# Move the low-part split of three latent-projection weight blocks from the vector engine to GpSimd, with a new semaphore, and issue the first block's split earlier

A Trainium2 kernel in raw Bass, reviewed for correctness before it was run.

## The reference

~~~python
import jax, jax.numpy as jnp
from jax import lax
import numpy as np
D_MODEL = 1024
BATCH = 1
SEQ = 512
DEPTH = 2
DEC_BATCH = 1
DEC_SEQ = 64
PAST_LEN = 512
CHUNK = 64
CONV_WIDTH = 3
D_CONV = D_MODEL
N_HEADS = 8
QK_NOPE = 128
QK_ROPE = 64
QK_DIM = QK_NOPE + QK_ROPE
V_DIM = D_MODEL // N_HEADS
Q_LORA = 384
KV_LORA = 256
D_FF = 4 * D_MODEL
ROPE_THETA = 10000.0
EPS = 1e-6
Q_BLOCK = 128
SM_SCALE = QK_DIM ** -0.5
NEG_INF = -1e30
OFF_C = D_CONV
OFF_X = 2 * D_CONV
OFF_Q = 3 * D_CONV
OFF_KV = OFF_Q + Q_LORA
OFF_PE = OFF_KV + KV_LORA
OFF_GA = OFF_PE + QK_ROPE
OFF_GB = OFF_GA + D_MODEL
D_IN = OFF_GB + D_MODEL
kernel_name = "hybrid_shortconv_mla_stream_step"
def rmsnorm(x, g):
    xf = x.astype(jnp.float32)
    y = xf * lax.rsqrt(jnp.mean(xf * xf, axis=-1, keepdims=True) + EPS)
    return (y * g.astype(jnp.float32)).astype(x.dtype)
def rope_tables(pos):
    inv = ROPE_THETA ** (-jnp.arange(0, QK_ROPE, 2, dtype=jnp.float32) / QK_ROPE)
    ang = pos.astype(jnp.float32)[:, None] * inv[None, :]
    return jnp.cos(ang), jnp.sin(ang)
def apply_rope(x, cos, sin):
    if x.ndim == 4:
        cos, sin = cos[:, None, :], sin[:, None, :]
    xf = x.astype(jnp.float32)
    x1, x2 = jnp.split(xf, 2, axis=-1)
    out = jnp.concatenate([x1 * cos - x2 * sin, x2 * cos + x1 * sin], axis=-1)
    return out.astype(x.dtype)
def short_conv(u, buf, w):
    L = u.shape[1]
    full = jnp.concatenate([buf, u], axis=1)
    y = sum(w[k][None, None, :] * full[:, k:k + L] for k in range(CONV_WIDTH))
    return y, full[:, -(CONV_WIDTH - 1):]
def mla_attention(q_nope, q_pe, q_pos, ckv, kpe, k_pos, w_uk, w_uv):
    B, Lq = q_nope.shape[0], q_nope.shape[1]
    k_nope = jnp.einsum('bkc,chd->bkhd', ckv, w_uk.reshape(KV_LORA, N_HEADS, QK_NOPE))
    v = jnp.einsum('bkc,chd->bkhd', ckv, w_uv.reshape(KV_LORA, N_HEADS, V_DIM))
    k_chunk = k_pos // CHUNK
    qb = min(Q_BLOCK, Lq)
    nb = Lq // qb
    qn_b = jnp.moveaxis(q_nope.reshape(B, nb, qb, N_HEADS, QK_NOPE), 1, 0)
    qp_b = jnp.moveaxis(q_pe.reshape(B, nb, qb, N_HEADS, QK_ROPE), 1, 0)
    qpos_b = q_pos.reshape(nb, qb)
    def block(args):
        qn, qp, qpos = args
        s = (jnp.einsum('bqhd,bkhd->bhqk', qn, k_nope)
             + jnp.einsum('bqhr,bkr->bhqk', qp, kpe)).astype(jnp.float32) * SM_SCALE
        mask = k_chunk[None, :] <= (qpos // CHUNK)[:, None]
        s = jnp.where(mask[None, None], s, NEG_INF)
        p = jax.nn.softmax(s, axis=-1).astype(v.dtype)
        return jnp.einsum('bhqk,bkhd->bqhd', p, v)
    out = lax.map(block, (qn_b, qp_b, qpos_b))
    return jnp.moveaxis(out, 0, 1).reshape(B, Lq, N_HEADS * V_DIM)
def layer(x, pos, conv_buf, past_ckv, past_kpe, past_pos,
          w_in, conv_w, w_uq, w_uk, w_uv, w_o, w1, w2,
          g_pre_mix, g_post_mix, g_pre_ffn, g_post_ffn, g_q, g_kv):
    B, L, _ = x.shape
    h = rmsnorm(x, g_pre_mix)
    z = h @ w_in
    b_g, c_g, xin, cq, ckv_raw, kpe_raw, ga, gb = jnp.split(
        z, [OFF_C, OFF_X, OFF_Q, OFF_KV, OFF_PE, OFF_GA, OFF_GB], axis=-1)
    yc, new_buf = short_conv(c_g * xin, conv_buf, conv_w)
    y_a = b_g * yc
    cos, sin = rope_tables(pos)
    q = (rmsnorm(cq, g_q) @ w_uq).reshape(B, L, N_HEADS, QK_DIM)
    q_nope, q_pe = q[..., :QK_NOPE], apply_rope(q[..., QK_NOPE:], cos, sin)
    ckv_new = rmsnorm(ckv_raw, g_kv)
    kpe_new = apply_rope(kpe_raw, cos, sin)
    if past_ckv is None:
        ckv_all, kpe_all, k_pos = ckv_new, kpe_new, pos
    else:
        ckv_all = jnp.concatenate([past_ckv, ckv_new], axis=1)
        kpe_all = jnp.concatenate([past_kpe, kpe_new], axis=1)
        k_pos = jnp.concatenate([past_pos, pos])
    y_b = mla_attention(q_nope, q_pe, pos, ckv_all, kpe_all, k_pos, w_uk, w_uv)
    merged = jax.nn.sigmoid(ga) * y_a + jax.nn.sigmoid(gb) * y_b
    x = x + rmsnorm(merged @ w_o, g_post_mix)
    f = jnp.square(jax.nn.relu(rmsnorm(x, g_pre_ffn) @ w1)) @ w2
    x = x + rmsnorm(f, g_post_ffn)
    return x, new_buf, ckv_new, kpe_new
def setup_inputs(seed: int = 0) -> dict:
    key = jax.random.key(seed)
    ks = jax.random.split(key, 24)
    f32 = jnp.float32
    def nrm(k, shape, scale):
        return jax.random.normal(k, shape, f32) * scale
    def gain(k, n):
        return 1.0 + 0.05 * jax.random.normal(k, (DEPTH, n), f32)
    return {
        "x_prompt": nrm(ks[0], (BATCH, SEQ, D_MODEL), 1.0),
        "x_sample": nrm(ks[1], (DEC_BATCH, DEC_SEQ, D_MODEL), 1.0),
        "cache_ckv": nrm(ks[2], (DEPTH, DEC_BATCH, PAST_LEN, KV_LORA), 1.0),
        "cache_kpe": nrm(ks[3], (DEPTH, DEC_BATCH, PAST_LEN, QK_ROPE), 1.0),
        "state_conv": nrm(ks[4], (DEPTH, DEC_BATCH, CONV_WIDTH - 1, D_CONV), 1.0),
        "w_in": nrm(ks[5], (DEPTH, D_MODEL, D_IN), D_MODEL ** -0.5),
        "conv_w": nrm(ks[6], (DEPTH, CONV_WIDTH, D_CONV), CONV_WIDTH ** -0.5),
        "w_uq": nrm(ks[7], (DEPTH, Q_LORA, N_HEADS * QK_DIM), Q_LORA ** -0.5),
        "w_uk": nrm(ks[8], (DEPTH, KV_LORA, N_HEADS * QK_NOPE), KV_LORA ** -0.5),
        "w_uv": nrm(ks[9], (DEPTH, KV_LORA, N_HEADS * V_DIM), KV_LORA ** -0.5),
        "w_o": nrm(ks[10], (DEPTH, D_MODEL, D_MODEL), D_MODEL ** -0.5),
        "w1": nrm(ks[11], (DEPTH, D_MODEL, D_FF), D_MODEL ** -0.5),
        "w2": nrm(ks[12], (DEPTH, D_FF, D_MODEL), D_FF ** -0.5),
        "g_pre_mix": gain(ks[13], D_MODEL),
        "g_post_mix": gain(ks[14], D_MODEL),
        "g_pre_ffn": gain(ks[15], D_MODEL),
        "g_post_ffn": gain(ks[16], D_MODEL),
        "g_q": gain(ks[17], Q_LORA),
        "g_kv": gain(ks[18], KV_LORA),
    }
def reference(x_prompt, x_sample, cache_ckv, cache_kpe, state_conv,
              w_in, conv_w, w_uq, w_uk, w_uv, w_o, w1, w2,
              g_pre_mix, g_post_mix, g_pre_ffn, g_post_ffn, g_q, g_kv):
    B, S, _ = x_prompt.shape
    P = cache_ckv.shape[2]
    Ls = x_sample.shape[1]
    pos_p = jnp.arange(S, dtype=jnp.int32)
    past_pos = jnp.arange(P, dtype=jnp.int32)
    pos_s = P + jnp.arange(Ls, dtype=jnp.int32)
    zero_buf = jnp.zeros((B, CONV_WIDTH - 1, D_CONV), x_prompt.dtype)
    xp, xs = x_prompt, x_sample
    ckv_p, kpe_p, conv_p, ckv_s, kpe_s, conv_s = [], [], [], [], [], []
    for l in range(DEPTH):
        wl = (w_in[l], conv_w[l], w_uq[l], w_uk[l], w_uv[l], w_o[l], w1[l], w2[l],
              g_pre_mix[l], g_post_mix[l], g_pre_ffn[l], g_post_ffn[l], g_q[l], g_kv[l])
        xp, bp, cp, kp = layer(xp, pos_p, zero_buf, None, None, None, *wl)
        xs, bs, cs, ksm = layer(xs, pos_s, state_conv[l], cache_ckv[l], cache_kpe[l],
                                past_pos, *wl)
        ckv_p.append(cp); kpe_p.append(kp); conv_p.append(bp)
        ckv_s.append(cs); kpe_s.append(ksm); conv_s.append(bs)
    return (xp, xs,
            jnp.stack(ckv_p), jnp.stack(kpe_p), jnp.stack(conv_p),
            jnp.stack(ckv_s), jnp.stack(kpe_s), jnp.stack(conv_s))
_drawn_inputs = setup_inputs
def setup_inputs(seed=0):
    import zlib
    import numpy as np
    out = dict(_drawn_inputs(seed))
    spreads = {}
    factors = {'g_q': 8.0}
    for name, (base, spread) in spreads.items():
        noise = np.random.default_rng([zlib.crc32(name.encode()), seed]).standard_normal(out[name].shape)
        drawn = base * np.exp(spread * noise) if base else spread * noise
        out[name] = __import__('jax').numpy.asarray(drawn.astype(out[name].dtype))
    for name, factor in factors.items():
        out[name] = (out[name] * factor).astype(out[name].dtype)
    return out
~~~

## The kernel before

This version passed the check below.

Parts that the change does not touch are left out, as marked.

~~~python
from contextlib import ExitStack
import numpy as np
import concourse.bass as bass
from concourse import mybir
F32 = mybir.dt.float32
F32R = mybir.dt.float32r
ALU = mybir.AluOpType
ACT = mybir.ActivationFunctionType
AXX = mybir.AxisListType.X
P = 128
D = 1024
DEPTH = 2
NP_, NS_ = 512, 64
NT = NP_ + NS_
NH = 288
PAST = 512
HEADS = 8
QL, KL = 384, 256
NOPE, ROPE = 128, 64
QK = NOPE + ROPE
DFF = 4 * D
CH = 64
EPS = 1e-6
SCALE = float(QK) ** -0.5
NEG = -1e30
KC = D // P
QC, CC = QL // P, KL // P
KT = NP_ // P
GROUPS = DFF // 512
N_P1, N_HEAD, N_WO, N_GRP = 6, 5, 8, 4
NB = N_P1 + N_HEAD * HEADS + N_WO + 2 * N_GRP * GROUPS
SLOT_P1 = [4, 1, 2, 3, 0, 4]
SLOT_HD = [1, 2, 3, 0, 4]
SLOT_WO = [1, 2, 3, 0, 4, 5, 6, 7]
SLOT_W1 = [1, 2, 3, 0]
SLOT_W2 = [4, 5, 6, 7]
SLOT_USES = [19, 19, 19, 19, 18, 8, 8, 8]
def n_head(h, i):
    return N_P1 + N_HEAD * h + i
def n_wo(m):
    return N_P1 + N_HEAD * HEADS + m
def n_w1(g, j):
    return n_wo(8) + j if g == 0 else n_wo(8) + 8 * g - 4 + j
def n_w2(g, j):
    return n_wo(8) + 8 + 8 * g + j if g < GROUPS - 1 else NB - 4 + j
def use_p1(b):
    return 2 if b == 5 else 1
def use_hd(h, i):
    return h + (3 if SLOT_HD[i] == 4 else 2)
def use_wo(m):
    s = SLOT_WO[m]
    return 11 if s == 4 else 10 if s < 4 else 1
def use_w1(g, j):
    return g + 11
def use_w2(g, j):
    return g + (12 if SLOT_W2[j] == 4 else 2)
RING = 184
POST_SUM_B = 0
P1_A, P1_B = [1, 3, 4, 5, 11, 15], [6, 8, 9, 10, 13, 17]
PRE_SUM = [2, 7]
P1_SUM = [12, 14, 16, 18]
# ... lines 62 to 65 left out
WO_A = [R3 + m for m in range(8)]
WO_SUM_A = R3 + 8
WO_B = [R3 + m for m in range(9, 17)]
FF_SUM_A = R3 + 17
FF_A = [R3 + m for m in (18, 20, 21, 22)]
WO_SUM_B = R3 + 19
FF_SUM_B = R3 + 24
FF_B = [R3 + m for m in (23, 25, 26, 27)]
# ... lines 74 to 76 left out
POST_SUM_A, NEXT_SUM_B = RING - 1, RING
assert r_w1(GROUPS - 1, 1, 3) == RING - 2
G_PRE, G_POST, G_FF, G_FPOST, G_Q, G_KV, G_CONV = 0, 8, 16, 24, 32, 35, 37
NG = 37 + 24
SWE, SWO = 1536, 1152
UQ, UK, UV, UKT, UPE = 0, 384, 640, 896, 1152
PO = [0, 128, 384, 768]
PTO = [0, 512, 896, 1152]
PCOLS = sum(P * (t + 1) for t in range(KT))
C_ID, C_ONE, C_EPS, C_GAIN = 0, P, 2 * P, 2 * P + 1 + NG
C_STATE = C_GAIN + (DEPTH + 1) * NG
N_CONST = C_STATE + DEPTH * KC * 2
OWN_1, OWN_PAIR, OWN_3, OWN_4 = 14, 30, 20, 17
OWN_L = OWN_1 + (HEADS // 2) * OWN_PAIR + OWN_3 + OWN_4
def bank(idx):
    return idx % 4
class Plan:
    def __init__(self, nc, ctx):
        self.nc = nc
        self.memory()
        self.ring = ctx.enter_context(nc.psum_tensor("ring", [P, 4, 512], F32))
        self.att = ctx.enter_context(nc.psum_tensor("att", [P, 4 * 512], F32))
        def semaphore(name):
            return ctx.enter_context(nc.semaphore(name))
        self.consts_landed = semaphore("consts_landed")
        self.x_landed0 = semaphore("x_landed0")
        self.x_landed1 = semaphore("x_landed1")
        self.x_landed2 = semaphore("x_landed2")
        self.x_landed3 = semaphore("x_landed3")
        self.x_landed4 = semaphore("x_landed4")
        self.x_landed5 = semaphore("x_landed5")
        self.x_landed6 = semaphore("x_landed6")
        self.x_landed7 = semaphore("x_landed7")
        self.tables_landed = semaphore("tables_landed")
        self.small_landed = semaphore("small_landed")
        self.cache_landed = semaphore("cache_landed")
        self.nat_landed = semaphore("nat_landed")
        self.slot0 = semaphore("slot0")
        self.slot1 = semaphore("slot1")
        self.slot2 = semaphore("slot2")
        self.slot3 = semaphore("slot3")
        self.slot4 = semaphore("slot4")
        self.slot5 = semaphore("slot5")
        self.slot6 = semaphore("slot6")
        self.slot7 = semaphore("slot7")
        self.weights_hi = semaphore("weights_hi")
        self.weights_lo = semaphore("weights_lo")
        self.small_hi = semaphore("small_hi")
        self.small_lo = semaphore("small_lo")
        self.ring_full = semaphore("ring_full")
        self.ring_free = semaphore("ring_free")
        self.w2_full = semaphore("w2_full")
        self.w2_free = semaphore("w2_free")
        self.squared = semaphore("squared")
        self.summed = semaphore("summed")
        self.rooted = semaphore("rooted")
        self.x_hi = semaphore("x_hi")
        self.x_lo = semaphore("x_lo")
        self.x_new = semaphore("x_new")
        self.latent_f = semaphore("latent_f")
        self.latent_hi = semaphore("latent_hi")
        self.latent_lo = semaphore("latent_lo")
        self.rope_swapped = semaphore("rope_swapped")
        self.rope_sum = semaphore("rope_sum")
        self.rope_hi = semaphore("rope_hi")
        self.rope_lo = semaphore("rope_lo")
        self.sample_kept = semaphore("sample_kept")
        self.projected = semaphore("projected")
        self.proj_hi = semaphore("proj_hi")
        self.proj_lo = semaphore("proj_lo")
        self.absorbed = semaphore("absorbed")
        self.abs_hi = semaphore("abs_hi")
        self.abs_lo = semaphore("abs_lo")
        self.pe_sample = semaphore("pe_sample")
        self.scored = semaphore("scored")
        self.row_max = semaphore("row_max")
        self.exped = semaphore("exped")
        self.normed = semaphore("normed")
        self.turned = semaphore("turned")
        self.turned_hi = semaphore("turned_hi")
        self.turned_lo = semaphore("turned_lo")
        self.pv_made = semaphore("pv_made")
        self.pv_read = semaphore("pv_read")
        self.gated = semaphore("gated")
        self.conv_first = semaphore("conv_first")
        self.merged = semaphore("merged")
        self.cache_hi = semaphore("cache_hi")
        self.cache_lo = semaphore("cache_lo")
        self.new_turned = semaphore("new_turned")
        self.s_scored = semaphore("s_scored")
        self.s_max = semaphore("s_max")
        self.s_exped = semaphore("s_exped")
        self.s_normed = semaphore("s_normed")
        self.s_turned = semaphore("s_turned")
        self.s_thi = semaphore("s_thi")
        self.s_tlo = semaphore("s_tlo")
        self.s_context = semaphore("s_context")
        self.s_chi = semaphore("s_chi")
        self.s_clo = semaphore("s_clo")
        self.s_valued = semaphore("s_valued")
        self.s_merged = semaphore("s_merged")
        self.f_made = semaphore("f_made")
        self.f_hi = semaphore("f_hi")
        self.f_lo = semaphore("f_lo")
        self.latents_stored = semaphore("latents_stored")
        self.conv_stored = semaphore("conv_stored")
        self.x_stored = semaphore("x_stored")
        self.dve_own = semaphore("dve_own")
        self.waits_apart = semaphore("waits_apart")
# ... lines 186 to 188 left out
    def memory(self):
# ... lines 190 to 192 left out
        def put(name, shape, dt=F32):
# ... lines 194 to 197 left out
            return self.nc.alloc_sbuf_tensor_at(name, shape, dt, offset=at)
        def split(name, shape, raw=False):
            hi = put(name + "_hi", shape, F32R)
            at = mark[0]
# ... lines 202 to 274 left out
        assert mark[0] <= slots
    def slot(self, s):
        if s < 5:
            return self.wh[:, s, :], self.wl[:, s, :], self.wraw[:, s, :]
# ... lines 279 to 295 left out
X_NXB, X_WOA, X_WOB, X_WOS, X_FFA, X_FFB, X_NXA = 0, 8, 16, 24, 28, 36, 44
# ... lines 297 to 300 left out
MIX_O = [(1, 0), (0, 0), (0, 1), (1, 1), (0, 2), (0, 3), (1, 2), (0, 4), (0, 5), (1, 3), (0, 6), (0, 7),
# ... lines 302 to 332 left out
def loads(nc, block, pl, x_in, consts, tables, blocks, small, uv, cache_t, cache_n, cache_pe, x_out):
    @block.sync
    def _(sp):
        def slot_load(L, n, s):
            sp.dma_start(pl.slot(s)[2], blocks[L * NB + n]).then_inc(pl.slots[s], 16)
        sp.dma_start(pl.consts[:, :], consts).then_inc(pl.consts_landed, 16)
        for i in range(4):
# ... lines 340 to 343 left out
        with sp.Fori(0, DEPTH) as L:
# ... lines 345 to 351 left out
            sp.dma_start(pl.sin[:, :], tables[1]).then_inc(pl.tables_landed, 16)
            sp.wait_ge(pl.ring_full, full(L, P1_B[0]))
            slot_load(L, 5, SLOT_P1[5])
            for i in range(N_HEAD):
                sp.wait_ge(pl.ring_full, full(L, P1_B[1 + i]))
                slot_load(L, n_head(0, i), SLOT_HD[i])
            with sp.Fori(0, HEADS // 2) as p:
                for e in range(2):
                    for i in range(N_HEAD):
                        if i == 2:
# ... lines 362 to 365 left out
                            else:
                                sp.dma_start(pl.sraw[:, :], small[L * 5 + (p + 1)][:, 0:SWE]) \
                                    .then_inc(pl.small_landed, 16)
                        sp.wait_ge(pl.ring_full, L * RING + p * 20 + (RING + r_hd(e, i, 1) + 1))
                        sp.dma_start(pl.slot(SLOT_HD[i])[2], blocks[L * NB + p * 10 + (n_head(e + 1, i))]) \
                            .then_inc(pl.slots[SLOT_HD[i]], 16)
            sp.wait_ge(pl.projected, L * 40 + 40)
# ... lines 373 to 389 left out
            with sp.Fori(0, GROUPS - 2) as g:
                for j in range(4):
                    sp.wait_ge(pl.ring_full, L * RING + g * 8 + (RING + r_w1(1, 1, j) + 1))
                    sp.dma_start(pl.slot(SLOT_W1[j])[2], blocks[L * NB + g * 8 + n_w1(2, j)]) \
                        .then_inc(pl.slots[SLOT_W1[j]], 16)
                for j in range(4):
                    sp.wait_ge(pl.w2_full, L * W2N + g * 16 + (W2N + 8 + 2 * j + 1 + 1))
                    sp.dma_start(pl.slot(SLOT_W2[j])[2], blocks[L * NB + g * 8 + n_w2(1, j)]) \
                        .then_inc(pl.slots[SLOT_W2[j]], 16)
            for j in range(4):
                sp.wait_ge(pl.ring_full, full(L, r_w1(GROUPS - 1, 1, j)))
                slot_load(L, n_w2(GROUPS - 1, j), SLOT_W1[j])
            sp.wait_ge(pl.w2_full, w2_filled(L, GROUPS - 2, 9))
            slot_load(L, NB, SLOT_P1[0])
        sp.wait_ge(pl.x_new, 32 * DEPTH + KC)
        sp.dma_start(x_out, pl.x[:, :, :]).then_inc(pl.x_stored, 16)
        sp.wait_ge(pl.x_stored, 16)
def sums(nc, block, pl):
    @block.gpsimd
    def _(pool):
        pool.sem_inc(pl.ring_full, RING)
        pool.sem_inc(pl.w2_full, W2N)
        pool.sem_inc(pl.ring_free, 4)
        pool.sem_inc(pl.w2_free, 4)
        pool.sem_inc(pl.summed, 2)
        pool.sem_inc(pl.s_valued, 1)
        pool.sem_inc(pl.pv_read, 1)
        def add(value, k, ss, sq, first):
            pool.wait_ge(pl.squared, value)
            pool.wait_ge(pl.summed, value + 1)
            if first:
                pool.sem_inc(pl.summed, 1)
            else:
                nc.gpsimd.tensor_tensor(ss, ss, sq[:, k % 2, :], ALU.add).then_inc(pl.summed, 1)
        def small_lo(value, n):
            pool.wait_ge(pl.small_hi, value)
            nc.gpsimd.tensor_tensor(pl.sl[:, 0:n], pl.sraw[:, 0:n], pl.sh[:, 0:n].bitcast(F32), ALU.subtract) \
                .then_inc(pl.small_lo, 1)
        for k in range(KC):
            add(k + 1, k, pl.ss[:, 0, :], pl.sq, k == 0)
        with pool.Fori(0, DEPTH) as L:
            for k in range(S_NXB, S_NXB + KC):
                add(square(L, k), k, pl.ss[:, 1, :], pl.sq, k == S_NXB)
            for k, part in ((S_CQA, 0), (S_CQA + 1, 0), (S_CQA + 2, 0), (S_KVA0, 2),
                            (S_CQB, 1), (S_CQB + 1, 1), (S_CQB + 2, 1), (S_KVB0, 3), (S_KVA1, 2), (S_KVB1, 3)):
                add(square(L, k), k, pl.ss1[:, part, :], pl.sq1, k in (S_CQA, S_KVA0, S_CQB, S_KVB0))
                if k == S_KVB0:
                    small_lo(L * 10 + 1, SWE)
            with pool.Fori(0, HEADS // 2) as p:
                small_lo(L * 10 + p * 2 + 2, SWO)
                small_lo(L * 10 + p * 2 + 3, SWE)
            def norm(at, mix):
                for k, (half, m) in enumerate(mix):
                    add(square(L, at + k), at + k, pl.ss[:, half, :], pl.sq, m == 0)
            norm(S_POSTA, [(0, m) for m in range(KC)])
            small_lo(L * 10 + 10, 1024)
            norm(S_MIX_O, MIX_O)
            norm(S_PREB, [(1, m) for m in range(KC)])
            norm(S_FPA, [(0, m) for m in range(KC)])
            norm(S_MIX_2, MIX_2)
def scalar_engine(nc, block, pl, x_in, kv_out, kpe_out, conv_out):
    act = nc.scalar
    @block.scalar
    def _(eng):
        def weight_hi(L, n, s, use):
            eng.wait_ge(pl.slots[s], (L * SLOT_USES[s] + use) * 16)
            hi, _, raw = pl.slot(s)
            act.activation(hi, raw, ACT.Copy).then_inc(pl.weights_hi, 1)
        def small_hi(L, j, n, more=0):
            eng.wait_ge(pl.small_landed, (L * 10 + (j + 1) + more) * 16)
            act.activation(pl.sh[:, 0:n], pl.sraw[:, 0:n], ACT.Copy).then_inc(pl.small_hi, 1)
        def square_of(src, L, k, sq, first=None):
            eng.wait_ge(pl.summed, square(L, k))
            out = sq[:, k % 2, :] if first is None else first
            act.activation(out, src, ACT.Square).then_inc(pl.squared, 1)
        def rooted(dst, L, idx, width):
# ... lines 466 to 468 left out
        def next_norm(L, m, half, col, x_new, part, k):
# ... lines 470 to 472 left out
            act.activation(pl.xh[:, m, cs], pl.x[:, m, cs], ACT.Copy, scale=col).then_inc(pl.x_hi, 1)
            square_of(pl.x[:, m, cs], L, k, pl.sq, pl.ss[:, half, :] if m == 0 else None)
        def apart():
            eng.sem_inc(pl.waits_apart, 1)
        def rope_halves(src, s_):
            for q in range(4):
# ... lines 479 to 483 left out
        for m in range(KC):
# ... lines 485 to 495 left out
            if m == 4:
                weight_hi(0, 0, SLOT_P1[0], use_p1(0))
        rooted(pl.rx2[:, cols(1)], 0, POST_SUM_B, D)
        with eng.Fori(0, DEPTH) as L:
            def latent_square(b, half, k):
                eng.wait_ge(pl.ring_free, freed(L, (P1_A, P1_B)[half][b]))
                src = pl.cq[:, b, cols(half)] if b < 3 else pl.kv[:, b - 3, cols(half)]
                part = {S_CQA: 0, S_CQB: 1, S_KVA0: 2, S_KVB0: 3}
                square_of(src, L, k, pl.sq1, pl.ss1[:, part[k], :] if k in part else None)
            for b in (1, 2):
                weight_hi(L, b, SLOT_P1[b], use_p1(b))
            for m in range(KC):
                next_norm(L, m, 1, pl.gain(L, G_PRE + m), L * 32 + m + 1, X_NXB + m, S_NXB + m)
# ... lines 509 to 530 left out
            for half in range(2):
                eng.wait_ge(pl.ring_full, full(L, (P1_A, P1_B)[half][5]))
                rope_halves(pl.ring[:, bank((P1_A, P1_B)[half][5]), 0:NH], pl.rope1_s)
                rooted(pl.rk[:, 1, cols(half)], L, P1_SUM[2 + half], KL)
# ... lines 535 to 548 left out
            with eng.Fori(0, HEADS // 2) as p:
                for e in range(2):
# ... lines 551 to 554 left out
                    def next_weight(i):
# ... lines 556 to 558 left out
                        hi, _, raw = pl.slot(s)
                        act.activation(hi, raw, ACT.Copy).then_inc(pl.weights_hi, 1)
                    def projected(j):
                        eng.wait_ge(pl.projected, L * 40 + p * 10 + (6 * e + j + 1))
# ... lines 563 to 686 left out
            rooted(pl.rx[:, cols(0)], L, FF_SUM_A, D)
            def f_hi(ready, parity, half, j):
                eng.wait_ge(pl.f_made, ready)
                act.activation(pl.fh[:, parity, j, cols(half)], pl.ff[:, j % 2, :], ACT.Copy).then_inc(pl.f_hi, 1)
            def f_ready(g, k):
# ... lines 692 to 710 left out
            def group_weight(g, j, which):
                s = (SLOT_W1, SLOT_W2)[which][j]
                use = (use_w1(2, j), use_w2(1, j))[which]
                eng.wait_ge(pl.slots[s], L * (16 * SLOT_USES[s]) + g * 16 + 16 * use)
                hi, _, raw = pl.slot(s)
                act.activation(hi, raw, ACT.Copy).then_inc(pl.weights_hi, 1)
            eng.wait_ge(pl.conv_stored, L * 16 + 16)
            for j in range(4):
                weight_hi(L, n_w1(2, j), SLOT_W1[j], use_w1(2, j))
            with eng.Fori(0, (GROUPS - 2) // 2) as i:
                for e in range(2):
# ... lines 722 to 725 left out
                    for j in range(4):
                        group_weight(i * 2 + (e + 1), j, 0)
            weight_hi(L, NB, SLOT_P1[0], SLOT_USES[SLOT_P1[0]] + use_p1(0))
            for m in range(KC):
                eng.wait_ge(pl.w2_free, L * W2N + 16 * (GROUPS - 1) + m + 1 + 4)
                square_of(pl.my[:, m, cols(0)], L, S_FPA + m, pl.sq, pl.ss[:, 0, :] if m == 0 else None)
            for k, (half, m) in enumerate(MIX_2):
                if half == 0:
                    next_norm(L, m, 0, pl.gain(L, G_PRE + m, 1), L * 32 + 24 + m + 1, X_NXA + m, S_MIX_2 + k)
                else:
                    if m == 2:
                        rooted(pl.rx2[:, cols(0)], L, POST_SUM_A, D)
                    eng.wait_ge(pl.w2_free, L * W2N + 16 * (GROUPS - 1) + 8 + m + 1 + 4)
                    square_of(pl.my[:, m, cols(1)], L, S_MIX_2 + k, pl.sq, pl.ss[:, 1, :] if m == 0 else None)
                if (half, m) == (0, 5):
                    rooted(pl.rx2[:, cols(1)], L, NEXT_SUM_B, D)
        eng.wait_ge(pl.latents_stored, 32 * DEPTH)
        eng.wait_ge(pl.conv_stored, 16 * DEPTH)
TURNED = ((1536, PTO[0], 512), (0, PTO[1], 384), (512, PTO[2], 384))
def score_tile(pl, t, width=None):
    at = (0, 128, 512, 1024)[t]
    return pl.att[:, at:at + P * (t + 1)]
def conv_weight(pl, L, p, e, tap):
    return pl.consts[:, bass.ds(L * NG + p * 6 + (C_GAIN + G_CONV + 3 * e + tap), 1)]
def vector_engine(nc, block, pl):
    dve = nc.vector
    @block.vector
    def _(eng):
        def minus(out, a, hi):
            return dve.tensor_tensor(out, a, hi.bitcast(F32), ALU.subtract)
        def weight_lo(L, n, s):
            eng.wait_ge(pl.weights_hi, L * NB + (n + 1))
            hi, lo, raw = pl.slot(s)
            minus(lo, raw, hi).then_inc(pl.weights_lo, 1)
        def inverted(dst, L, idx, e):
            eng.wait_ge(pl.rooted, root(L, e))
            dve.reciprocal(dst, dst).then_inc(pl.ring_free, 1)
        dve.memset(pl.my[:, :, cols(1)], 0.0)
        dve.memset(pl.ss[:, 1, :], 1.0)
        eng.wait_ge(pl.consts_landed, 16)
        for m in range(KC):
            eng.wait_ge(pl.x_hi, m + 1)
            dve.scalar_tensor_tensor(out=pl.xl[:, m, cols(0)], in0=pl.x[:, m, cols(0)],
                                     scalar=pl.const(C_GAIN + G_PRE + m), in1=pl.xh[:, m, cols(0)].bitcast(F32),
                                     op0=ALU.mult, op1=ALU.subtract).then_inc(pl.x_lo, 1)
        weight_lo(0, 0, SLOT_P1[0])
        inverted(pl.rx2[:, cols(1)], 0, POST_SUM_B, 0)
        with eng.Fori(0, DEPTH) as L:
            def residual(half, idx, post, pre, part, between=None):
                cs = cols(half)
                eng.wait_ge(pl.ring_free, freed(L, idx))
                for m in range(KC + 2):
                    if m < KC:
                        own.step(dve.tensor_tensor(pl.my[:, m, cs], pl.my[:, m, cs], pl.rx2[:, cs], ALU.mult))
                    if 1 <= m <= KC:
                        own.wait(back=1 if m < KC else 0)
                        dve.scalar_tensor_tensor(out=pl.x[:, m - 1, cs], in0=pl.my[:, m - 1, cs],
                                                 scalar=post(m - 1), in1=pl.x[:, m - 1, cs],
                                                 op0=ALU.mult, op1=ALU.add).then_inc(pl.x_new, 1)
                    if m >= 2:
                        eng.wait_ge(pl.x_hi, x_part(L, part + m - 2))
                        dve.scalar_tensor_tensor(out=pl.xl[:, m - 2, cs], in0=pl.x[:, m - 2, cs], scalar=pre(m - 2),
                                                 in1=pl.xh[:, m - 2, cs].bitcast(F32), op0=ALU.mult,
                                                 op1=ALU.subtract).then_inc(pl.x_lo, 1)
                    if between:
                        between(m)
            own = Own(eng, pl.dve_own, L * OWN_L, OWN_1)
            def scaled_out(dst, idx, half):
                eng.wait_ge(pl.ring_full, full(L, idx))
                dve.tensor_tensor(dst, pl.ring[:, bank(idx), 0:NH], pl.rx[:, cols(half)], ALU.mult) \
                    .then_inc(pl.ring_free, 1)
            def latent(b, half):
                dst = pl.cq[:, b, cols(half)] if b < 3 else pl.kv[:, b - 3, cols(half)]
                scaled_out(dst, (P1_A, P1_B)[half][b], half)
            def first_latent(half):
                rx = pl.rx[:, cols(half)]
                eng.wait_ge(pl.rooted, root(L, 1 + half))
                own.step(dve.reciprocal(rx, rx))
                own.wait()
                latent(0, half)
                dve.tensor_tensor(pl.rx2[:, cols(half)], rx, rx, ALU.mult).then_inc(pl.ring_free, 1)
            for b in (1, 2):
                weight_lo(L, b, SLOT_P1[b])
            for i in range(4):
                eng.wait_ge(pl.x_landed[4 + i], 16)
            def latents_between(m):
                if m == 1:
                    first_latent(0)
                if m == 4:
                    weight_lo(L, 3, SLOT_P1[3])
                if m == 7:
                    latent(1, 0)
            residual(1, POST_SUM_B, lambda m: pl.gain(L, G_FPOST + m, -1), lambda m: pl.gain(L, G_PRE + m), X_NXB,
                     latents_between)
            weight_lo(L, 4, SLOT_P1[4])
            for b in range(2, 4):
                latent(b, 0)
            first_latent(1)
            latent(1, 1)
            weight_lo(L, 5, SLOT_P1[5])
            latent(2, 1)
            weight_lo(L, n_head(0, 0), SLOT_HD[0])
            latent(3, 1)
            weight_lo(L, n_head(0, 1), SLOT_HD[1])
            latent(4, 0)
            weight_lo(L, n_head(0, 2), SLOT_HD[2])
            inverted(pl.rk[:, 0, cols(0)], L, P1_SUM[0], 3)
            latent(4, 1)
            inverted(pl.rk[:, 0, cols(1)], L, P1_SUM[1], 4)
            eng.wait_ge(pl.ring_free, freed(L, P1_SUM[1]))
            for b in range(QC):
# ... lines 837 to 839 left out
            for half in range(2):
                cs, idx = cols(half), (P1_A, P1_B)[half][5]
                eng.wait_ge(pl.ring_full, full(L, idx))
                eng.wait_ge(pl.rope_swapped, L * 10 + half + 1)
# ... lines 844 to 857 left out
                if half == 0:
                    weight_lo(L, n_head(0, 3), SLOT_HD[3])
            eng.wait_ge(pl.ring_free, freed(L, P1_SUM[3]))
            for c in range(CC):
# ... lines 862 to 867 left out
            with eng.Fori(0, HEADS // 2) as p:
                own = Own(eng, pl.dve_own, L * OWN_L + p * OWN_PAIR + OWN_1, OWN_PAIR)
                for e in range(2):
                    def of_head(per_head, j):
                        return L * (HEADS * per_head) + p * (2 * per_head) + (e * per_head + j + 1)
                    def ring_value(i, half, more):
                        return L * RING + p * 20 + (r_hd(e, i, half) + 1 + more)
                    def entry(i, half):
                        eng.wait_ge(pl.ring_full, ring_value(i, half, RING))
                        return pl.ring[:, bank(r_hd(e, i, half)), 0:NH]
                    def head_out(dst, i, half, factor):
# ... lines 879 to 882 left out
                    def next_weight(i):
                        n = n_head(e, 4) if i == 0 else n_head(e + 1, i - 1)
                        eng.wait_ge(pl.weights_hi, L * NB + p * 10 + (n + 1))
                        hi, lo, raw = pl.slot(SLOT_HD[4 if i == 0 else i - 1])
                        minus(lo, raw, hi).then_inc(pl.weights_lo, 1)
                    def proj_lo(j, lo, src, hi):
                        eng.wait_ge(pl.proj_hi, of_head(4, j))
                        minus(lo, src, hi).then_inc(pl.proj_lo, 1)
                    head_out(pl.gb[:, cols(0)], 0, 0, pl.rx)
                    head_out(pl.gb[:, cols(1)], 0, 1, pl.rx)
# ... lines 893 to 917 left out
                    dve.tensor_tensor(pl.qal[:, :, to], pl.att[:, 1536:1664].rearrange("p (c q) -> p c q", c=2),
                                      pl.qah[:, :, to].bitcast(F32), ALU.subtract).then_inc(pl.abs_lo, 1)
                    for t in range(KT):
                        eng.wait_ge(pl.scored, of_head(4, max(t, 1)))
# ... lines 922 to 925 left out
                    own.wait()
                    dve.tensor_scalar(pl.nmx[:, :], pl.mx[:, :], -SCALE, None, ALU.mult).then_inc(pl.row_max, 1)
                    head_out(pl.cv[:, cols(0)], 2, 0, pl.rx2)
                    eng.wait_ge(pl.exped, of_head(4, KT - 1))
                    own.step(dve.reciprocal(pl.ri[:, :], pl.rs[:, :]))
                    own.wait()
                    for t in range(KT):
                        tile = pl.probs[:, PO[t]:PO[t] + P * (t + 1)]
                        dve.tensor_scalar(tile, tile, pl.ri[:, t:t + 1], None, ALU.mult).then_inc(pl.normed, 1)
                    head_out(pl.cv[:, cols(1)], 2, 1, pl.rx2)
                    next_weight(2)
# ... lines 937 to 979 left out
            def merged_lo(i, m, t):
                eng.wait_ge(pl.x_hi, x_part(L, i))
                dve.scalar_tensor_tensor(out=pl.xl[:, m, t], in0=pl.my[:, m, t], scalar=0.5,
                                         in1=pl.xh[:, m, t].bitcast(F32), op0=ALU.mult, op1=ALU.subtract) \
                    .then_inc(pl.x_lo, 1)
            def cache_lo(i, lo, src, hi):
                eng.wait_ge(pl.cache_hi, L * 4 + i + 1)
                minus(lo, src, hi).then_inc(pl.cache_lo, 1)
            for k in range(HEADS):
                merged_lo(X_WOA + k, k, cols(0))
# ... lines 990 to 996 left out
            def s_max(t):
                eng.wait_ge(pl.s_scored, L * 4 + t + 1)
                own.step(dve.tensor_reduce(pl.stat[:, 0:1], pl.att[:, 0:NT], AXX, ALU.max))
                own.wait()
                dve.tensor_scalar(pl.stat[:, 1:2], pl.stat[:, 0:1], -SCALE, None, ALU.mult).then_inc(pl.s_max, 1)
            def s_normed(t):
                eng.wait_ge(pl.s_exped, L * 4 + t + 1)
                own.step(dve.reciprocal(pl.stat[:, 3:4], pl.stat[:, 2:3]))
                own.wait()
                dve.tensor_scalar(pl.ps[:, :], pl.ps[:, :], pl.stat[:, 3:4], None, ALU.mult).then_inc(pl.s_normed, 1)
            def s_turned_lo(t):
                eng.wait_ge(pl.s_thi, L * 4 + t + 1)
# ... lines 1009 to 1061 left out
            def hidden(ring_end, made, idx, parity, half, j, after=False):
                eng.wait_ge(pl.ring_full, ring_end + RING)
                dve.tensor_tensor(pl.ft[:, j % 2, :], pl.ring[:, bank(idx), 0:NH], pl.rx[:, cols(half)], ALU.mult) \
                    .then_inc(pl.ring_free, 1)
# ... lines 1066 to 1106 left out
            def group_weight(g, j, which):
                n = (n_w1(2, j), n_w2(1, j))[which]
                eng.wait_ge(pl.weights_hi, L * NB + g * 8 + (n + 1))
                hi, lo, raw = pl.slot((SLOT_W1, SLOT_W2)[which][j])
                minus(lo, raw, hi).then_inc(pl.weights_lo, 1)
            for k in range(16):
                w2_out(w2_filled(L, 0, k), k, first=True)
# ... lines 1114 to 1116 left out
            with eng.Fori(0, (GROUPS - 2) // 2) as i:
                for e in range(2):
                    for k in range(8):
                        idx = r_w1(2 + e, k // 4, k % 4)
                        hidden(L * RING + i * 16 + (idx + 1), L * 64 + i * 16 + (8 * (e + 2) + k + 1),
                               idx, e, k // 4, k % 4)
                        if k % 2 == 1:
                            group_weight(i * 2 + e, k // 2, 1)
                    for k in range(16):
                        w2_out(L * W2N + i * 32 + (W2N + 16 * (e + 1) + k + 1), k)
                        if k % 4 == 2:
                            group_weight(i * 2 + (e + 1), k // 4, 0)
            weight_lo(L, NB, SLOT_P1[0])
            g = GROUPS - 1
            next_gain = lambda m: pl.gain(L, G_PRE + m, 1)
# ... lines 1132 to 1139 left out
            residual(0, POST_SUM_A, ffn_post_gain, next_gain, X_NXA,
                     between=lambda m: w2_out(w2_filled(L, g, 11 + m), 11 + m) if 1 <= m <= 4 else None)
            inverted(pl.rx2[:, cols(1)], L, NEXT_SUM_B, 12)
            own.done()
# ... lines 1144 to 1153 left out
def tensor_engine(nc, block, pl):
# ... lines 1155 to 1166 left out
    ALL = slice(0, P)
    @block.tensor
    def _(eng):
        def norm_sum(L, idx, ss, k):
            eng.wait_ge(pl.ring_free, may_fill(L, idx))
            eng.wait_ge(pl.summed, square(L, k) + 2)
            pe.matmul(pl.ring[:, bank(idx), 0:NH], ones, ss, start=True, stop=True).then_inc(pl.ring_full, 1)
        eng.wait_ge(pl.x_lo, 1)
        norm_sum(0, POST_SUM_B, pl.ss[:, 1, :], -KC)
        with eng.Fori(0, DEPTH) as L:
            def block_half(L_ring, idx, s, half, weight=None, x_ready=None, k0=0, k1=KC):
                if k0 == 0:
                    eng.wait_ge(pl.ring_free, L_ring + (idx + 1))
                if weight is not None:
                    eng.wait_ge(pl.weights_lo, weight)
                hi, lo, _ = pl.slot(s)
                out = pl.ring[:, bank(idx), 0:NH]
                for k in range(k0, k1):
                    if x_ready:
                        eng.wait_ge(pl.x_lo, x_ready(k))
                    w = slice(k * P, (k + 1) * P)
                    last = mm3(pe, out, (hi[:, w], lo[:, w]), rows_of(xs, ALL, k, cols(half)), k == 0, k == KC - 1)
                if k1 == KC:
                    last.then_inc(pl.ring_full, 1)
            def latent_block(b, half):
                ready = (lambda k: L * 52 + (8 * half + k + 1)) if b == 0 else None
                block_half(L * RING, (P1_A, P1_B)[half][b], SLOT_P1[b], half, L * NB + (b + 1), ready)
            for half in range(2):
                latent_block(0, half)
                norm_sum(L, PRE_SUM[half], pl.ss[:, half, :], S_NXB + 8 * half - 1)
                for b in range(1, 4):
                    latent_block(b, half)
            latent_block(4, 0)
            norm_sum(L, P1_SUM[0], pl.ss1[:, 0, :], S_CQA + 2)
            latent_block(4, 1)
            norm_sum(L, P1_SUM[1], pl.ss1[:, 1, :], S_CQB + 2)
            latent_block(5, 0)
            norm_sum(L, P1_SUM[2], pl.ss1[:, 2, :], S_KVA1)
            latent_block(5, 1)
            norm_sum(L, P1_SUM[3], pl.ss1[:, 3, :], S_KVB1)
            with eng.Fori(0, HEADS // 2) as p:
                for e in range(2):
                    def of_head(per_head, j):
                        return L * (HEADS * per_head) + p * (2 * per_head) + (e * per_head + j + 1)
                    def head_block(i):
                        for half in range(2):
                            block_half(L * RING + p * 20, r_hd(e, i, half), SLOT_HD[i], half,
                                       L * NB + p * 10 + (n_head(e, i) + 1) if half == 0 else None)
                    def small_w(at, c):
                        return rows_of(small, ALL, slice(at + c * P, at + (c + 1) * P))
# ... lines 1217 to 1272 left out
                    head_block(4)
            def wo(m, half, k0=0, k1=KC, ready=None):
                weight = L * NB + (n_wo(m) + 1) if half == 0 and k0 == 0 else None
                block_half(L * RING, (WO_A, WO_B)[half][m], SLOT_WO[m], half, weight, ready, k0, k1)
# ... lines 1277 to 1325 left out
            eng.wait_ge(pl.sample_kept, L + 1)
            eng.sem_inc(pl.waits_apart, 1)
            for c in range(CC):
                last = pe.transpose(att[0:NS_, 1536 + P * c:1536 + P * (c + 1)], pl.kv_sample[:, c, :], ident)
# ... lines 1330 to 1366 left out
            def w1(L_ring, L_weight, g):
                for half in range(2):
                    for j in range(4):
                        weight = L_weight + (n_w1(g, j) + 1) if half == 0 else None
                        block_half(L_ring, r_w1(g, half, j), SLOT_W1[j], half, weight)
            def w2_block(free, f_ready, weight, slots, parity, m, half):
                k_ring = 8 * half + m
                eng.wait_ge(pl.w2_free, free + k_ring)
                if m == 0:
                    eng.wait_ge(pl.f_lo, f_ready + 4 * (half + 1))
                if half == 0 and m % 2 == 0:
                    eng.wait_ge(pl.weights_lo, weight + m // 2)
                hi, lo, _ = pl.slot(slots[m // 2])
                out = att[:, 512 * (k_ring % 4):512 * (k_ring % 4) + NH]
# ... lines 1381 to 1414 left out
def kernel(x_prompt, x_sample, cache_ckv, cache_kpe, state_conv, w_in, conv_w, w_uq, w_uk, w_uv, w_o, w1, w2,
# ... lines 1416 to 1490 left out
    for name, a in (("x", x_in), ("consts", consts), ("tables", tables), ("blocks", blocks), ("small", small),
                    ("uv", uv), ("cache_t", cache_t), ("cache_n", cache_n), ("cache_pe", cache_pe)):
        arrays[name + "_in"] = np.ascontiguousarray(a)
        args.append(nc.dram_tensor(name + "_in", a.shape, F32, kind="ExternalInput").ap())
    for name, shape in (("x", (P, KC, NT)), ("kv", (DEPTH, P, CC, NT)), ("kpe", (DEPTH, ROPE, NT)),
                        ("conv", (DEPTH, P, KC, 4))):
        args.append(nc.dram_tensor(name + "_out", shape, F32, kind="ExternalOutput").ap())
# ... lines 1498 to 1506 left out
~~~

## The change

The low halves of weight blocks 1 to 3 of each layer are now computed on GpSimd, which relieves the vector engine at the start of a layer while it runs the residual. A new semaphore, `early_lo`, tells the tensor engine when each of the three is ready. The vector engine adds three to `weights_lo` in one step, so every later threshold on that semaphore keeps its value. The split of block 0 before the loop moves into the startup loop at `m == 5`, so the first projection can start sooner.

~~~diff
--- before.py
+++ after.py
@@ -34,8 +34,9 @@
 SLOT_WO = [1, 2, 3, 0, 4, 5, 6, 7]
 SLOT_W1 = [1, 2, 3, 0]
 SLOT_W2 = [4, 5, 6, 7]
 SLOT_USES = [19, 19, 19, 19, 18, 8, 8, 8]
+EARLY = (1, 2, 3)
 def n_head(h, i):
     return N_P1 + N_HEAD * h + i
 def n_wo(m):
     return N_P1 + N_HEAD * HEADS + m
@@ -120,8 +121,9 @@
         self.slot6 = semaphore("slot6")
         self.slot7 = semaphore("slot7")
         self.weights_hi = semaphore("weights_hi")
         self.weights_lo = semaphore("weights_lo")
+        self.early_lo = semaphore("early_lo")
         self.small_hi = semaphore("small_hi")
         self.small_lo = semaphore("small_lo")
         self.ring_full = semaphore("ring_full")
         self.ring_free = semaphore("ring_free")
@@ -420,17 +422,25 @@
             if first:
                 pool.sem_inc(pl.summed, 1)
             else:
                 nc.gpsimd.tensor_tensor(ss, ss, sq[:, k % 2, :], ALU.add).then_inc(pl.summed, 1)
+        def early_lo(L, i):
+            hi, lo, raw = pl.slot(SLOT_P1[EARLY[i]])
+            pool.wait_ge(pl.weights_hi, L * NB + (EARLY[i] + 1))
+            nc.gpsimd.tensor_tensor(lo, raw, hi.bitcast(F32), ALU.subtract).then_inc(pl.early_lo, 1)
         def small_lo(value, n):
             pool.wait_ge(pl.small_hi, value)
             nc.gpsimd.tensor_tensor(pl.sl[:, 0:n], pl.sraw[:, 0:n], pl.sh[:, 0:n].bitcast(F32), ALU.subtract) \
                 .then_inc(pl.small_lo, 1)
         for k in range(KC):
             add(k + 1, k, pl.ss[:, 0, :], pl.sq, k == 0)
         with pool.Fori(0, DEPTH) as L:
+            early_lo(L, 0)
+            early_lo(L, 1)
             for k in range(S_NXB, S_NXB + KC):
                 add(square(L, k), k, pl.ss[:, 1, :], pl.sq, k == S_NXB)
+                if k == S_NXB + 1:
+                    early_lo(L, 2)
             for k, part in ((S_CQA, 0), (S_CQA + 1, 0), (S_CQA + 2, 0), (S_KVA0, 2),
                             (S_CQB, 1), (S_CQB + 1, 1), (S_CQB + 2, 1), (S_KVB0, 3), (S_KVA1, 2), (S_KVB1, 3)):
                 add(square(L, k), k, pl.ss1[:, part, :], pl.sq1, k in (S_CQA, S_KVA0, S_CQB, S_KVB0))
                 if k == S_KVB0:
@@ -767,9 +777,10 @@
             eng.wait_ge(pl.x_hi, m + 1)
             dve.scalar_tensor_tensor(out=pl.xl[:, m, cols(0)], in0=pl.x[:, m, cols(0)],
                                      scalar=pl.const(C_GAIN + G_PRE + m), in1=pl.xh[:, m, cols(0)].bitcast(F32),
                                      op0=ALU.mult, op1=ALU.subtract).then_inc(pl.x_lo, 1)
-        weight_lo(0, 0, SLOT_P1[0])
+            if m == 5:
+                weight_lo(0, 0, SLOT_P1[0])
         inverted(pl.rx2[:, cols(1)], 0, POST_SUM_B, 0)
         with eng.Fori(0, DEPTH) as L:
             def residual(half, idx, post, pre, part, between=None):
                 cs = cols(half)
@@ -803,17 +814,14 @@
                 own.step(dve.reciprocal(rx, rx))
                 own.wait()
                 latent(0, half)
                 dve.tensor_tensor(pl.rx2[:, cols(half)], rx, rx, ALU.mult).then_inc(pl.ring_free, 1)
-            for b in (1, 2):
-                weight_lo(L, b, SLOT_P1[b])
+            eng.sem_inc(pl.weights_lo, len(EARLY))
             for i in range(4):
                 eng.wait_ge(pl.x_landed[4 + i], 16)
             def latents_between(m):
                 if m == 1:
                     first_latent(0)
-                if m == 4:
-                    weight_lo(L, 3, SLOT_P1[3])
                 if m == 7:
                     latent(1, 0)
             residual(1, POST_SUM_B, lambda m: pl.gain(L, G_FPOST + m, -1), lambda m: pl.gain(L, G_PRE + m), X_NXB,
                      latents_between)
@@ -1189,9 +1197,12 @@
                 if k1 == KC:
                     last.then_inc(pl.ring_full, 1)
             def latent_block(b, half):
                 ready = (lambda k: L * 52 + (8 * half + k + 1)) if b == 0 else None
-                block_half(L * RING, (P1_A, P1_B)[half][b], SLOT_P1[b], half, L * NB + (b + 1), ready)
+                if half == 0 and b in EARLY:
+                    eng.wait_ge(pl.early_lo, L * len(EARLY) + b)
+                weight = L * NB + (b + 1) if b not in EARLY else None
+                block_half(L * RING, (P1_A, P1_B)[half][b], SLOT_P1[b], half, weight, ready)
             for half in range(2):
                 latent_block(0, half)
                 norm_sum(L, PRE_SUM[half], pl.ss[:, half, :], S_NXB + 8 * half - 1)
                 for b in range(1, 4):
~~~

## The check

The check is the build for the chip, then a run in the instruction-level simulator with its race detector on. The run must end, and the outputs must be finite and agree with the reference within bounds. The ways it can end:

A. it passes
B. a data race: two accesses to the same memory (SBUF, PSUM or DRAM) that nothing orders, a PSUM bank conflict among them
C. a semaphore race: a wait that different increments can meet, or an increment or clear that is not ordered with a wait and can change what the wait sees
D. deadlock or hang: instructions wait on each other for ever, whether the build finds the cycle, the simulator stops, or the run times out
E. NaN or inf turns up in an output or on the way
F. wrong values: finite, but they differ from the reference by more than the check allows
G. a read of memory that was never written or still holds another tile's data, or an access out of bounds
H. the build refuses the kernel: no space, an operand or instruction that the hardware rules do not allow, or a check of the builder such as low-precision accumulation
I. the chip stops the program with an error

## The review, before the run

**Counts on `early_lo`.** Pool makes three increments per layer, in order. PE waits `L * len(EARLY) + b`: 1, 2, 3 in layer 0 and 4, 5, 6 in layer 1. `EARLY` holds the blocks 1, 2, 3 and `SLOT_P1` puts them in slots 1, 2, 3. Only `half == 0` waits; half 1 follows in PE program order. Safe.

**Counts on `weights_lo`.** Layer 0 has block 0 (+1), then `eng.sem_inc(pl.weights_lo, len(EARLY))` (total 4), then block 4 (5) and block 5 (6). PE waits 1, 5 and 6, and later thresholds are unchanged. Layer 1 starts at NB+1, because block NB is split at the end of trip 0.

**Pool reading `hi` and `raw`.** `pool.wait_ge(pl.weights_hi, L * NB + (EARLY[i] + 1))` follows ACT's copy. ACT itself waited for the slot's DMA, so both operands are ordered.

**Reuse of `wl`, `wh` and `wraw` in slots 1 to 3.**
- The earlier PE reads end before SP reloads the slot, and the reload precedes `weights_hi`.
- The next reload waits `full(L, P1_B[1 + i])`. PE reaches that point only after its `early_lo` wait, so Pool has finished reading. Safe.

**Deadlock around block 3.**
- Pool stops after the add for `S_NXB + 1` until `weights_hi` covers block 3.
- `summed` starts two ahead, so ACT can still square m = 2 and m = 3; only m = 4 would block.
- The line with `weight_hi(L, 3)` is not shown. The old DVE wait at m == 4 came with x_new issued only up to m = 3, so a version that ran must place it no later than `next_norm(3)`. No cycle.
- DVE at m == 1 needs only block 0 and `PRE_SUM[0]`. At m == 7 it needs block 1, which Pool splits before any add of the layer.

**Startup move.** At m == 5 DVE waits for `weights_hi` ≥ 1. ACT supplies it after its own m == 4 and waits for nothing from DVE beyond that. Safe.

**Orderings that the removed DVE waits on `weights_hi` used to give.** The residual overwrites `my[:, m, cols(1)]`, which ACT squared in MIX_2. That stays ordered through `summed`, the `NEXT_SUM_B` matmul, `rooted` and `inverted`. From m = 2 the `x_hi` wait gives the rest.

**Operands.** GpSimd does the same subtract into an F32R output in `small_lo`. Everything is in SBUF and of equal shape, and the arithmetic is unchanged.

**Least trusted place: the bare `sem_inc` in trip 0.**
- It follows `weight_lo(0, 0)`, two `scalar_tensor_tensor` instructions, and `inverted`, with no wait that proves block 0's subtract has completed.
- The `rooted` wait depends on PE's `x_lo` ≥ 1 and on `summed`, not on `weights_lo`.
- The Trainium skill's PSUM page says a sequencer-only instruction waits for dispatch, not completion. The +3 could then meet PE's wait for 1 while `wl` slot 4 is still being written.
- By time it is covered. By the VectorE page's fp32 `tensor_tensor` formula, the [128, 1024] subtract takes about 1.2 µs from m == 5. ACT still has to do the copies and squares for m = 6 and 7 and a root, over 2 µs, before DVE may pass `inverted`.
- In trip 1 the `own.wait` calls inside `residual(0, ...)` come after block NB's subtract and close the gap.
- So the values should be right. The verdict depends on whether the detector treats a same-engine `sem_inc` as in order with earlier completions. If it does not, the report is a semaphore race on `weights_lo`, or a data race on `wl` slot 4.

In-order treatment on one engine seems slightly more likely, and every other suspicion closed.

A 0.49, B 0.10, C 0.29, D 0.05, E 0.01, F 0.03, G 0.01, H 0.01, I 0.01

Forecast: A

## The result

The version failed with a semaphore race.

~~~text
SemaphoreRace: DVE (I-2801) increments semaphore 122:weights_lo from 1 to 4 and is not ordered after PE (I-9715)'s wait for it >= 1, which can be met by DVE (I-2790) (incremented it to 1) and also by this update: on hardware the wait may pass after either.
~~~

## The repair

A later version passed the same check. Against the failing version:

~~~diff
--- before.py
+++ after.py
@@ -809,28 +809,28 @@
                 dst = pl.cq[:, b, cols(half)] if b < 3 else pl.kv[:, b - 3, cols(half)]
                 scaled_out(dst, (P1_A, P1_B)[half][b], half)
             def first_latent(half):
                 rx = pl.rx[:, cols(half)]
                 eng.wait_ge(pl.rooted, root(L, 1 + half))
                 own.step(dve.reciprocal(rx, rx))
                 own.wait()
                 latent(0, half)
                 dve.tensor_tensor(pl.rx2[:, cols(half)], rx, rx, ALU.mult).then_inc(pl.ring_free, 1)
-            eng.sem_inc(pl.weights_lo, len(EARLY))
             for i in range(4):
                 eng.wait_ge(pl.x_landed[4 + i], 16)
             def latents_between(m):
                 if m == 1:
                     first_latent(0)
                 if m == 7:
                     latent(1, 0)
             residual(1, POST_SUM_B, lambda m: pl.gain(L, G_FPOST + m, -1), lambda m: pl.gain(L, G_PRE + m), X_NXB,
                      latents_between)
+            eng.sem_inc(pl.weights_lo, len(EARLY))
             weight_lo(L, 4, SLOT_P1[4])
             for b in range(2, 4):
                 latent(b, 0)
             first_latent(1)
             latent(1, 1)
             weight_lo(L, 5, SLOT_P1[5])
             latent(2, 1)
             weight_lo(L, n_head(0, 0), SLOT_HD[0])
             latent(3, 1)
~~~

## Which parts matter

Each of these was run through the same check:

- only the part of the repair at lines 818 to 818 (from `eng.sem_inc(pl.weights_lo, len(EARLY))`) of the failing version: deadlocked ("DeadlockException: Deadlock detected! / simulate(): machine quiescent with 8 timeline(s) still parked — deadlock: /   core 0 I-1881: parked on DeviceAcquire { device: Engine { engine: Activation, component: WAIT_STAGE }, role: OTHER, parts: DeviceParts { mask: 65535, mode: 0 } }")
- only the part of the repair at lines 828 to 828 (from `weight_lo(L, 4, SLOT_P1[4])`) of the failing version: failed with a semaphore race, as before

## Why

**The fault.** `eng.sem_inc(pl.weights_lo, len(EARLY))` at the top of the DVE loop body adds three to a semaphore on which PE may still be waiting for one.

**The numbers.** Before the loop, DVE increments `weights_lo` only once, in `weight_lo(0, 0, SLOT_P1[0])`. That increment rides on the subtract that writes block 0's low half. The bare `sem_inc` in trip 0 is the next increment, so it takes the count "from 1 to 4", as the message says.

PE's first use of block 0 waits for `L * NB + (b + 1)`, which is 1 with `L` and `b` both 0. That wait should mean that block 0's low half is written. A count raised by the three alone would also satisfy it.

**What would have to order them.** By the message, the `sem_inc` is not ordered after PE's wait, which it can also meet. Between the subtract and the `sem_inc`, the shown DVE code has two more `scalar_tensor_tensor` instructions and `inverted`, whose wait is on `rooted`. The root behind it needs the sum that PE makes in `norm_sum(0, POST_SUM_B, ...)`. PE issues that sum before its loop, and so before its wait for 1. Nothing DVE waits for there comes from PE past that wait. Nor does DVE wait for its own subtract to complete.

**Why the earlier version could pass.** It raised the count 1 to 2 with `weight_lo(L, 1, ...)`, which was not ordered behind PE either. That increment, however, was attached to a DVE datapath instruction, queued behind block 0's subtract. The Trainium skill's PSUM page says a sequencer-only instruction waits only for earlier work to be dispatched, not completed, so a bare increment loses that order. That the detector draws exactly this line is inference.

**The repair.** It has two halves, and both are needed.
- Removing the early `sem_inc` takes the race away. With only the late one added, the early one stayed and the race was reported as before.
- Adding the increment after `residual(...)` restores the count. With only the removal, the run deadlocked. In code order, DVE's splits of blocks 0, 4 and 5 then bring the count to 1, 2 and 3, while PE's waits stay at 1, 5 and 6. PE is thus served three splits late from block 4 on. The print names only a parked Activation instruction, so which wait starved first is not settled.

**Why it is a cure.** Inside `residual`, `latents_between(1)` calls `first_latent(0)`. It waits for `rooted`, and `latent(0, 0)` inside it waits for `full(L, P1_A[0])`. PE raises that `ring_full` value only with the last matmul of block 0, half 0, after its `weights_lo` wait. DVE therefore reaches the moved `sem_inc` only once that wait has passed. Half 1's wait for the same count may still be pending there, but PE has already seen that count in half 0. The delay blocks nobody, because PE waits on `early_lo` for blocks 1 to 3 and next needs a higher `weights_lo` count for block 4.

**Not involved.** The Pool subtracts, the `early_lo` counts and the move of block 0's split to `m == 5` all remain in the version that passed.

**Not settled.** Block 0's wait stands in both halves, and the message does not say which half I-9715 belongs to. Whether trip 1 would also have been reported is not shown.

## On a chip

It could do harm: by the Trainium skill's PSUM page a bare sequencer increment may fire while an earlier engine instruction is still running, so PE could start block 0 with a half-written `wl` slot and give wrong values. In practice DVE must first pass the `rooted` wait in `inverted`, which probably gives the subtract time to finish. No chip run is shown.

## The review in hindsight

The review named the right line and the right mechanism: "The +3 could then meet PE's wait for 1 while `wl` slot 4 is still being written." It then chose A, with C at 0.29.

Two steps turned it away. "By time it is covered" weighed durations, but the check asks for an ordering, and a duration is not one. "In-order treatment on one engine seems slightly more likely" was assumed, against the skill rule the review had just cited.

The code offered a firmer test. Of everything DVE waits for between block 0's subtract and the `sem_inc`, nothing is signalled by PE after its `weights_lo` wait. On PE, the `rooted` wait leads back to `norm_sum(0, POST_SUM_B, ...)`, which stands before PE's loop. The review had found this itself: it "depends on PE's `x_lo` ≥ 1 and on `summed`, not on `weights_lo`". The old `weight_lo(L, 1, ...)` had no such signal either and passed, but its increment rode on an engine instruction; the bare one has neither order. That closes no suspicion, so the forecast should have followed it.

The remark that `own.wait` closes the gap in trip 1 covers only the completion of block NB's subtract. It does not place the increment after PE's wait, which is the order the message names. For the data the remark is right, since either increment then follows the subtract; whether the check would ask for more in trip 1 is not shown.

The other findings, on `early_lo`, slot reuse and the `weights_lo` thresholds, fit the repaired version, which keeps all of that.

## What to carry to other kernels

When a change replaces increments that rode on engine instructions with one bare `sem_inc` to keep later thresholds, list every wait at or below the new value that the increment is not meant to meet and that may still be pending. Check for each that it is proved passed before the bare increment, through something the waiter signals after that wait, or that it repeats a count which the same engine is proved to have passed already, or that before the engine issues the bare one it has waited for the completion of every increment which that wait counts, its own earlier bare ones apart (for increments on its own engine instructions, a wait or an explicit drain). An earlier engine instruction on the same engine, with no wait for it and no explicit drain in between, is no such proof, since a sequencer increment follows dispatch and not completion, and an estimate of time is none either. If the increment is moved, check that no wait needs its count before the new place.
